# A change to a kernel

A Trainium2 kernel in raw Bass. Each change is traced through the code before it is run; then its result is given, and at the end why.

## The inputs

From the reference program:

~~~python
D_MODEL = 1024
BATCH = 1
SEQ = 256
DEPTH = 2
CHUNK = 64
Q_BLOCK = 128
HEAD_DIM = 64
FOX_HEADS = 8
FOX_DIM = FOX_HEADS * HEAD_DIM
GLA_HEADS = 4
GLA_DK = 64
GLA_DV = 128
GLA_QK = GLA_HEADS * GLA_DK
GLA_V = GLA_HEADS * GLA_DV
GLA_RANK = 16
GLA_TAU = 16.0
MIX_WIDTH = FOX_DIM + GLA_V
IN_COLS = 3 * FOX_DIM + FOX_HEADS + 2 * GLA_QK + 2 * GLA_V + GLA_RANK
S5_GROUP = 16
S5_GROUPS = D_MODEL // S5_GROUP
S5_STATE = 64
D_FF = 2816
N_EXPERTS = 8
TOP_K = 2
EXPERT_FF = 2816
N_EVEN = (DEPTH + 1) // 2
N_ODD = DEPTH // 2
EPS = 1e-6
N_MIXERS = 2
D_PLE = 256
RMS_EPS = 1e-6
SSD_EXPAND = 2
SSD_D_INNER = SSD_EXPAND * D_MODEL
SSD_HEAD_DIM = 64
SSD_HEADS = SSD_D_INNER // SSD_HEAD_DIM
SSD_GROUPS = 8
SSD_D_STATE = 128
SSD_CONV = 5
SSD_CHUNK = 128
SSD_BC = SSD_GROUPS * SSD_D_STATE
SSD_CONV_DIM = SSD_D_INNER + 4 * SSD_BC
SSD_IN_DIM = SSD_D_INNER + SSD_CONV_DIM + 2 * SSD_HEADS
GRID_W = 64
NA_HEAD_DIM = 64
NA_HEADS = D_MODEL // NA_HEAD_DIM
NA_WIN_ROWS = 8
def setup_inputs(seed=0):
    out = dict(first_inputs(seed))
    for name, value in second_inputs(seed + 1).items():
        if name != "x":
            out[name + "_2"] = value
    return out
def setup_inputs(seed=0):
    import zlib
    import numpy as np
    out = dict(_drawn_inputs(seed))
    spreads = {}
    factors = {'e_gla_b2': 8.0,
     'e_gla_norm': 3.807,
     'o_norm_mix': 6.099,
     'o_mod_mix_b': 3.305,
     'o_lam_re': 64.0,
     'o_log_dt': 2.887,
     'o_b_re': 3.283,
     'o_c_re': 2.778,
     'o_c_im': 3.23,
     'ffn1_norm_2': 4.876,
     'mix_norm_2': 2.843,
     'ffn2_norm_2': 7.508,
     'ple_norm_2': 58.613,
     'ple_post_norm_2': 44.857,
     'ssd_d_2': 64.0,
     'ssd_norm_2': 3.977,
     'na_q_norm_2': 28.363,
     'na_k_norm_2': 28.62,
     'na_rpb_2': 64.0,
     'ssd_conv_b_2': 5.815}
    for name, (base, spread) in spreads.items():
        noise = np.random.default_rng([zlib.crc32(name.encode()), seed]).standard_normal(out[name].shape)
        drawn = base * np.exp(spread * noise) if base else spread * noise
        out[name] = __import__('jax').numpy.asarray(drawn.astype(out[name].dtype))
    for name, factor in factors.items():
        out[name] = (out[name] * factor).astype(out[name].dtype)
    return out
~~~

## The kernel

This version passes the check below. Parts that the changes do not touch are left out, as marked.

~~~python
import math
from contextlib import ExitStack
import concourse.bass as bass
from concourse import mybir
F32 = mybir.dt.float32
F32R = mybir.dt.float32r
I32 = mybir.dt.int32
U32 = mybir.dt.uint32
ALU = mybir.AluOpType
ACT = mybir.ActivationFunctionType
P = 128
D = 1024
T = 256
# ... lines 14 to 17 left out
SETS = 3
# ... lines 19 to 38 left out
    def up(self, ins):
        ins.then_inc(self.sem, 1)
        self.n += 1
    def wait(self, eng):
        eng.wait_ge(self.sem, self.v + self.n)
def program(nc, A, out, stages=ORDER):
# ... lines 45 to 62 left out
    store_area, store_area_r = sb_both("store_area", [P, 85 * T])
# ... lines 64 to 72 left out
    route = sb("route", [P, 16, 10])
# ... lines 74 to 80 left out
    ident = sb("ident", [P, P])
# ... lines 82 to 94 left out
    banks = [ctx.enter_context(nc.psum_tensor(f"bank{i}", [P, 512], F32)) for i in range(8)]
    bank_sum, bank_x = banks[7], banks[6]
# ... lines 97 to 118 left out
    bu_ready, bu_turned, turned, scanned, back_c, w_ready, w_used, y_ready, y_read, y_gelu, glu_sig = (
        sem(n) for n in ("bu_ready", "bu_turned", "turned", "scanned", "back_c", "w_ready", "w_used", "y_ready", "y_read",
                         "y_gelu", "glu_sig"))
    (logit_ready, tok_tr, tok_cp, gap_ready, gap_exp, mask_ready, pos_ready, routed, pick_ready, pick_tr, pick_cp, gathered,
     gather_cp, scattered, scatter_read) = (sem(n) for n in (
# ... lines 124 to 133 stand in the diff
    down_freed = sem("down_freed")
    p_in, p_tr, p_cp, post_sq, post_sum, post_std = (sem(n) for n in ("p_in", "p_tr", "p_cp", "post_sq", "post_sum", "post_std"))
    ple_gate = sem("ple_gate")
    high_used = sem("high_used")
    gate_x = sem("gate_x")
# ... lines 139 to 163 left out
    for t, rows in enumerate(ROWS):
# ... lines 165 to 173 left out
    for row, name in ((QN_ROW, "na_q_norm_2"), (KN_ROW, "na_k_norm_2")):
        for half in range(2):
            vec_loads.append((vrows[row:row + 1, 1, 64 * half:64 * half + 64], A[name]))
# ... lines 177 to 194 left out
        for name, needs, vec in ((f"ffn1_{i}", f"ffn1_{i}", "ffn1_norm_2"), (f"mix_{i}", ("ssd_in", "na_in")[i], "mix_norm_2"),
                                 (f"ffn2_{i}", f"ffn2_{i}", "ffn2_norm_2"), (f"ple_{i}", f"ple_{i}", "ple_norm_2")):
# ... lines 197 to 202 left out
        before = dict(even_in="em", even_ffn="ef", s5_in="om", moe="of", final="final", ffn1_0="ffn1_0", ssd_in="mix_0",
                      ffn2_0="ffn2_0", ple_0="ple_0", ffn1_1="ffn1_1", na_in="mix_1", ffn2_1="ffn2_1", ple_1="ple_1")
# ... lines 205 to 220 left out
    def repeat(eng, first, count, body, outer=0):
        done = 0
        if count >= 2 * SETS and first >= SETS:
# ... lines 224 to 227 left out
            done = loops * SETS
        for c in range(done, count):
# ... lines 230 to 232 left out
    has = lambda name: name in stages
# ... lines 234 to 254 left out
    class Attention:
        def __init__(self, first, heads, q, k, v, out, widths, mask, bias):
            self.first, self.heads, self.q, self.k, self.v, self.out = first, heads, q, k, v, out
            self.widths, self.mask, self.bias = widths, mask, bias
# ... lines 259 to 262 left out
    FOX = Attention(0, 8, fox_q, fox_k, fox_v, lambda j: act[:, j, :], (P, T),
                    lambda h, a: causal[:, 1, :] if a == 0 else causal[:, 0:2, :].rearrange("p a t -> p (a t)"),
                    lambda h, a: (ident[0:8, h:h + 1].to_broadcast([8, P]), fox_cum[0:8, 0, 0:T if a else P]))
# ... lines 266 to 286 left out
    prep_banks = (banks[prep_set], banks[prep_set + 1], bank_x, bank_sum)
# ... lines 288 to 293 left out
    pick, pick_w, pick_t = area(16, 2), area(18, 2), area(20, 2)
    ramp1 = area(22, 1)
    xg_r = store_area_r[:, 0:8 * T].rearrange("p (k t) -> p k t", t=T)
    HIGH, LOW = slice(0, P), slice(P, T)
    MOE_HIGH = 23
    HIDDEN = slice(T, 2 * T)
    LOGIT, TOP, TOPI, GATE, CHOSEN, POS, MISC = 0, 2, 4, 6, 8, 10, 12
    NH = 32
    ssd_seg = [[flat2(area(48, 6)), flat2(area(54, 6))], [flat2(hT[:, 0:6, :]), flat2(act[:, 16:22, :])]]
# ... lines 303 to 308 stand in the diff
    d_rows = sb("d_rows", [16, P + 2])
    conv_buf = silu_g[:, :, :].rearrange("p r t -> p (r t)")[:, 0:4 * 260].rearrange("p (j t) -> p j t", t=260)
    na_q, na_k, na_v = area(0, 8), area(8, 8), area(16, 8, D)
    na_bias = flat2(area(24, 24)).rearrange("p (h r c) -> p h r c", h=16, c=64)
    NA = Attention(n_fox, 16, na_q, na_k, na_v, lambda j: act[:, j, :], (T, T),
                   lambda h, a: window[:, :].rearrange("p (b c) -> p b c", b=1).to_broadcast([P, 4, 64]),
# ... lines 315 to 317 left out
    def high_area(first, n):
        return store_area_r[:, first * T:(first + n) * T].rearrange("p (k t) -> p k t", t=T)
    act_hi = high_area(48, KF)
    as_f = lambda ap: ap.bitcast(F32)
# ... lines 322 to 336 left out
    def gate_up_high_pair(u, k):
        at = high_place(u) * T
        return store_area_r[:, at:at + 2 * KD * T].rearrange("p (s k m) -> p s k m", s=2, m=COLS)[:, :, k, :]
    def down_wide(u, rounded=False):
        return (ring_r if rounded else ring)[:, 2 * u.r:2 * u.r + 2, :].rearrange("p s f -> p (s f)").rearrange("p (j m) -> p j m", m=WIDE)
    def down_high_wide(i):
        at = (MOE_HIGH + 22 * (i % 2)) * T
        return store_area_r[:, at:at + 22 * T].rearrange("p (j m) -> p j m", m=WIDE)
# ... lines 345 to 373 left out
    with nc.Block() as block:
        @block.sync
        def _(sp):
# ... lines 377 to 379 left out
            def load(u, s, src):
                kk, m = src.shape[1], src.shape[2]
                sp.dma_start(slot(u, s, kk)[:, :, 0:m], src).then_inc(slot_full[2 * u.r + s], 16)
            def small_loads():
                for dst, src in vec_loads[::2]:
                  sp.dma_start(dst, src).then_inc(vec_in, 16)
                for dst, src in COL_LOADS:
                  sp.dma_start(dst, src).then_inc(cols_in, 16)
# ... lines 388 to 390 left out
                if has("s5_prep"):
                    for n, name in enumerate(("o_lam_re", "o_lam_im")):
# ... lines 393 to 532 left out
        def _(pool):
# ... lines 534 to 540 left out
            fill(ident[:, :], 0.0)
# ... lines 542 to 550 left out
            select(ident[:, :], ALU.not_equal, 1.0, -1, 1)
# ... lines 552 to 571 left out
            def s5_angles():
                pool.wait_ge(s5_cols, 1)
                for c in range(NS // 2):
# ... lines 575 to 579 left out
                    tally.up(nc.gpsimd.tensor_scalar(k, r2, MAGIC, None, ALU.add))
                    tally.wait(pool)
                    tally.up(nc.gpsimd.tensor_scalar(k, k, MAGIC, None, ALU.subtract))
                    tally.wait(pool)
                    nc.gpsimd.tensor_tensor(r2, r2, k, ALU.subtract).then_inc(range_ready, 1)
            def s5_main():
# ... lines 586 to 588 left out
                for i in range(NS + 1):
                    if i < NS:
                        pool.wait_ge(bu_turned, i + 1)
                        t = s5_t[i % 2]
                        nc.gpsimd.tensor_tensor(t[:, 0, 0, :], t[:, 0, 0, :], t[:, 1, 1, :], ALU.add)
                        nc.gpsimd.tensor_tensor(t[:, 0, 1, :], t[:, 0, 1, :], t[:, 1, 0, :], ALU.subtract).then_inc(turned, 1)
                    if i >= 1:
                        j = i - 1
                        pool.wait_ge(scanned, j + 1)
                        if j >= 2:
                            pool.wait_ge(w_used, j - 1)
                        nc.gpsimd.tensor_tensor(s5_u2[j % 2], s5_z[j % 2], s5_sin_t[:, j:j + 1, :].to_broadcast([P, 2, T]), ALU.mult)\
# ... lines 601 to 612 stand in the diff
                        y = arena[:, 2 * j * T:(2 * j + 2) * T].rearrange("p (k t) -> p k t", t=T)
                        nc.gpsimd.tensor_tensor(y, y, act[:, 2 * j:2 * j + 2, :], ALU.mult).then_inc(y_gated, 1)
            for stage in stages:
                if stage == "s5_prep":
                    s5_angles()
# ... lines 618 to 622 left out
        def _(pe):
# ... lines 624 to 627 left out
            for b in range(4):
                for j in range(2):
                    k = 2 * b + j
                    for a in range(2):
                        i = nc.tensor.transpose(banks[b][:, j * T + a * P:j * T + (a + 1) * P],
                                                x_tok[:, a, k * P:(k + 1) * P], ident[:, :])
                i.then_inc(x_tr, 1)
            pe.wait_ge(vec_in, 16 * len(vec_loads))
            for t in range(5):
                n = VEC_ROWS[t]
                i = nc.tensor.transpose((bank_x if t < 4 else bank_sum)[:, (t % 4) * P:(t % 4) * P + n],
                                        vrows[0:n, t, :], ident[0:n, 0:n])
# ... lines 640 to 688 left out
            def mod_sums(u, parts, bank):
                for s in range(2):
                    for t in range(2):
                        i = mm(bank[:, 2 * s + t:2 * s + t + 1], parts[:, s, t * P:(t + 1) * P], ones[:, 0:1],
# ... lines 693 to 845 left out
            def even_mixer():
# ... lines 847 to 888 left out
                for hd in range(4):
                    pe.wait_ge(gla_masked, hd + 1)
# ... lines 891 to 894 left out
                for hd in range(4):
                    pe.wait_ge(gla_sq, hd // 2 + 1)
# ... lines 897 to 948 left out
            def moe():
# ... lines 950 to 1047 left out
                spread = (bank_sum, bank_x, banks[2 * moe_set(1) + 1], banks[2 * moe_set(2) + 1])
                def expert(e, n):
# ... lines 1050 to 1052 left out
                    for s in range(n // P):
                        for a in range(2):
                            i = nc.tensor.transpose(turned[:, s * T + a * P:s * T + (a + 1) * P],
                                                    pick_w[:, a, s * P:(s + 1) * P], ident[:, :])
# ... lines 1057 to 1081 left out
            def ssd():
# ... lines 1083 to 1096 left out
                pe.wait_ge(dt_ready, 1)
                for n, rows in enumerate((run_rows, dt_rows)):
                    for s in range(2):
                        nc.tensor.transpose(bank_x[:, n * P + s * 64:n * P + s * 64 + 64], rows[0:64, 0, s * P:(s + 1) * P],
                                            ident[0:64, 0:64])
                nc.tensor.transpose(bank_x[:, T:T + 16], d_rows[:, 0:P], ident[0:16, 0:16]).then_inc(dt_tr, 1)
                pe.wait_ge(xs_ready, 12)
                pe.wait_ge(dt_cols, 1)
                row_banks = (0, 1, 2, 5)
                def pair(g, n):
                    if n == 0:
                        pe.wait_ge(weights_f, g + 1)
                        pe.wait_ge(weights_b, g + 1)
                    if g >= 1:
                        pe.wait_ge(pair_read, 2 * g - 1 + n)
                    for j in range(2):
                        hd = 2 * n + j
                        o = banks[3 + n][64 * j:64 * j + 64, :]
                        f, b = (ssd_seg[g % 2][d][:, hd * 3 * P:(hd + 1) * 3 * P] for d in range(2))
                        xf, xb = (ssd_x[g % 2][d][:, :, hd * 64:(hd + 1) * 64] for d in range(2))
# ... lines 1117 to 1120 left out
                    i.then_inc(pair_ready, 1)
                for g in range(9):
                    if g < 8:
                        if g >= 1:
                            pe.wait_ge(xdt_ready, g)
                        for s in range(2):
                            for j in range(2):
                                i = nc.tensor.transpose(bank_x[:, s * T + j * P:s * T + (j + 1) * P],
                                                        arena[:, (2 * g + j) * T + s * P:(2 * g + j) * T + (s + 1) * P], ident[:, :])
                        i.then_inc(xs_tr, 1)
                        bf, cf, bb, cb = (arena[:, (16 + 8 * n + g) * T:(17 + 8 * n + g) * T] for n in range(4))
                        if g >= 1:
                            pe.wait_ge(cb_masked, 2 * g)
                        mm(bank_sum[:, 0:T], bf[:, 0:P], cf, start=True, stop=True)
                        mm(bank_sum[:, T:3 * P], bf[:, P:T], cf[:, P:T], start=True, stop=True).then_inc(cb_ready, 1)
                        pe.wait_ge(cb_masked, 2 * g + 1)
                        mm(bank_sum[:, 0:P], bb[:, 0:P], cb[:, 0:P], start=True, stop=True)
                        mm(bank_sum[:, P:3 * P], bb[:, P:T], cb, start=True, stop=True).then_inc(cb_ready, 1)
                        for d in range(2):
# ... lines 1140 to 1150 stand in the diff
                            pair(g - 1, n)
                for k in range(16):
                    if k % 8 == 0:
                        pe.wait_ge(y_sq, k // 8 + 1)
                    i = mm(bank_sum[:, 0:T], ones[:, 0:P], sq[:, k, :] if k < 8 else hT[:, k - 8, :], start=(k == 0), stop=(k == 15))
                i.then_inc(y_sum, 1)
# ... lines 1157 to 1193 left out
            def ple(stage):
                i = int(stage[4])
                pe.wait_ge(p_in, 16 * (i + 1))
                for f in range(2):
                    for a in range(2):
                        ins = nc.tensor.transpose(bank_x[:, f * T + a * P:f * T + (a + 1) * P],
                                                  p_tok[:, a, f * P:(f + 1) * P], ident[:, :])
# ... lines 1201 to 1254 left out
        def _(se):
# ... lines 1256 to 1258 left out
            for dst, src in loads[:6]:
                nc.scalar.dma_start(dst, src).then_inc(vec_in, 16)
            se.wait_ge(c_in, 16)
            activation(csil[:, :], c_raw_cols[:, :], ACT.Silu).then_inc(csil_ready, 1)
            for dst, src in loads[6:]:
                nc.scalar.dma_start(dst, src).then_inc(vec_in, 16)
            def norm(name, meanwhile=None):
# ... lines 1266 to 1277 left out
                activation(std[:, 0:T], bank_sum[:, 0:T], ACT.Sqrt, bias=small[:, 0:1], scale=1.0 / D).then_inc(std_ready, 1)
                if shift:
                    for k in range(KD):
                        se.wait_ge(scaled, KD * n + k + 1)
                        if name == "ef":
                            activation(h_hi[:, k, :], hT[:, k, :], ACT.Identity, bias=shift(k)).then_inc(h_high, 1)
                        else:
                            activation(hT[:, k, :], hT[:, k, :], ACT.Identity, bias=shift(k)).then_inc(h_ready, 1)
# ... lines 1286 to 1357 left out
            def softplus_of_minus_abs(x, p):
# ... lines 1359 to 1362 left out
                activation(x[1], x[1], ACT.Ln, bias=ones[0:p, 0:1]).then_inc(soft_ready, 1)
            def attention(at):
                def exps(h):
                    g = at.first + h
                    se.wait_ge(score_max, g + 1)
                    for a in range(2):
                        ins = activation(probs[:, h % PROBS, at.span(a)], probs[:, h % PROBS, at.span(a)], ACT.Exp,
                                         bias=row_max[:, h % 2, a:a + 1], accum_out=row_sum[:, h % 2, a:a + 1])
# ... lines 1371 to 1388 left out
            def even_mixer():
# ... lines 1390 to 1410 left out
                activation(soft[:, 0:2, :], soft[:, 0:2, :], ACT.Ln, bias=ones[:, 0:1]).then_inc(soft_ready, 1)
# ... lines 1412 to 1414 left out
                activation(gla_qd[:, :, :], gla_qd[:, :, :], ACT.Exp, scale=1.0 / 16.0).then_inc(query_exp, 1)
                def key(i):
# ... lines 1417 to 1419 left out
                    activation(kd, kd, ACT.Exp, scale=-1.0 / 16.0).then_inc(key_exp, 1)
# ... lines 1421 to 1434 left out
            def s5_prep():
                se.wait_ge(prm_in, 48)
                activation(prm(3, 2), prm(2, 2), ACT.Exp).then_inc(s5_dt, 1)
                se.wait_ge(s5_expo, 1)
                activation(prm(6), prm(7), ACT.Exp).then_inc(s5_mag, 1)
                se.wait_ge(s5_red, 1)
                activation(prm(8), prm(5), ACT.Sin)
                activation(prm(9), prm(5), ACT.Sin, scale=0.5).then_inc(s5_sin, 1)
            def s5_tables():
                for c in range(NS // 4):
# ... lines 1445 to 1450 left out
                    activation(r, r, ACT.Sin, scale=-2.0 * PI_IN, bias=small[:, HALF_PI_COL:HALF_PI_COL + 1]).then_inc(tab_ready, 1)
            def s5_in():
                norm("om")
                for step, dst in enumerate((bT, cT)):
# ... lines 1455 to 1460 left out
                    if step == 1:
                        for half in range(2):
                            ins = activation(cT[2][:, 4 * half:4 * half + 4, :].rearrange("p m s -> p (m s)"), prep_banks[half][:, :], ACT.Copy,
                                             scale=-1.0)
# ... lines 1465 to 1475 left out
            def moe():
# ... lines 1477 to 1483 left out
                activation(route[:, MISC:MISC + 2, 1:2], route[:, MISC:MISC + 2, 0:1], ACT.Exp).then_inc(gap_exp, 1)
                se.wait_ge(routed, 1)
                def expert(e, n):
# ... lines 1487 to 1496 left out
                    for j in range(4):
                        se.wait_ge(gathered, e * 4 + (j + 1))
                        src = (banks[(2 * moe_set(0), 2 * moe_set(2), 2 * moe_set(1), 2 * moe_set(0) + 1)[j]] if split else
                               (bank_sum, bank_x)[j % 2])[:, 0:2 * n]
                        activation((xg_r if split else xg)[:, 2 * j:2 * j + 2, 0:n], src.rearrange("p (k t) -> p k t", k=2),
# ... lines 1502 to 1538 left out
                def down_high_parts(i, e):
                    u = Unit(first + GU_UNITS + i, e * 5)
                    se.wait_ge(unit_done, u.at(-1))
                    for s, (j, m) in enumerate(DOWN_PARTS):
# ... lines 1543 to 1549 left out
            def ssd():
# ... lines 1551 to 1553 left out
                activation(small[0:64, 8:9], small[0:64, ALOG_COL:ALOG_COL + 1], ACT.Exp).then_inc(a_exp, 1)
                for g in range(2):
                    ins = activation(d_rows[:, 64 * g:64 * g + 64], d_rows[:, P + g:P + g + 1].to_broadcast([16, 64]), ACT.Copy)
# ... lines 1557 to 1559 left out
                activation(dt_rows[0:64, 0, :], banks[2 * u.r][0:64, 0:T], ACT.Identity, bias=small[0:64, DTB_COL:DTB_COL + 1]).then_inc(evac, 1)
                se.wait_ge(evac, first + 1)
                tally.up(activation(run_rows[0:64, 0, :], dt_rows[0:64, 0, :], ACT.Abs))
                tally.wait(se)
                tally.up(activation(run_rows[0:64, 0, :], run_rows[0:64, 0, :], ACT.Exp, scale=-1.0))
                tally.wait(se)
                activation(run_rows[0:64, 0, :], run_rows[0:64, 0, :], ACT.Ln, bias=ones[0:64, 0:1]).then_inc(dt_soft, 1)
# ... lines 1567 to 1569 left out
                for i in range(13):
# ... lines 1571 to 1575 left out
                        for s in range(2):
                            ins = activation(conv_buf[:, 2 * s:2 * s + 2, 2:2 + T],
                                             banks[2 * u.r + s][:, :].rearrange("p (j t) -> p j t", t=T), ACT.Copy)
                        ins.then_inc(evac, 1)
                    if i >= 1:
# ... lines 1581 to 1590 stand in the diff
                        se.wait_ge(pair_ready, 16)
                    activation(flat((sq, hT)[half][:, :, :]), arena[:, 8 * half * T:8 * (half + 1) * T], ACT.Square).then_inc(y_sq, 1)
                se.wait_ge(y_sum, 1)
                activation(std[:, 0:T], bank_sum[:, 0:T], ACT.Sqrt, bias=small[:, 0:1], scale=1.0 / 2048).then_inc(y_std, 1)
            def load_biases():
                for half, low in ((0, -2), (1, -3)):
                    for i in range(6):
                        src = bass.AP(tensor=A["na_rpb_2"].tensor, offset=(low + i + 7) * 31 + 15 - 63,
                                      ap=[[1, 64], [15 * 31, 16], [1, 64]])
                        nc.scalar.dma_start(na_bias[64 * half:64 * half + 64, :, i, :], src).then_inc(rpb_in, 16)
            def na():
                norm("mix_1", meanwhile=load_biases)
                first = base["na_in"]
                def roots(n):
# ... lines 1605 to 1607 left out
                    for j in range(2):
                        ins = activation(std[:, j * 2 * T:(j + 1) * 2 * T], banks[6 + j][:, :], ACT.Sqrt, bias=small[:, 0:1], scale=1.0 / 64)
# ... lines 1610 to 1627 left out
            def ple(stage):
                i = int(stage[4])
                nc.scalar.dma_start(p_tok, A["p_2"][i, 0].rearrange("(a p) m -> p a m", p=P)).then_inc(p_in, 16)
                def turned():
                    se.wait_ge(p_tr, i + 1)
                    activation(flat(pT), bank_x[:, :], ACT.Copy).then_inc(p_cp, 1)
# ... lines 1634 to 1638 left out
                def gate(c):
                    u = Unit(base[stage] + 2 + c)
                    se.wait_ge(unit_done, u.at(1))
                    for s, done in ((0, ple_gate), (1, evac)):
                        activation(flat(act[:, 4 * c + 2 * s:4 * c + 2 * s + 2, :]), banks[2 * u.r + s][:, :], ACT.Sigmoid).then_inc(done, 1)
                gate(0)
                se.wait_ge(post_sum, i + 1)
                activation(std[:, 0:T], bank_sum[:, 0:T], ACT.Sqrt, bias=small[:, 0:1], scale=1.0 / D).then_inc(post_std, 1)
# ... lines 1647 to 1673 left out
        def _(ve):
# ... lines 1675 to 1680 left out
            def vectors_in():
                ve.wait_ge(vec_tr, 1)
                for t in range(5):
                    n = VEC_ROWS[t]
                    i = nc.vector.tensor_copy(vc[:, t, 0:n], (bank_x if t < 4 else bank_sum)[:, (t % 4) * P:(t % 4) * P + n])
# ... lines 1686 to 1715 left out
            def products_in_place(u, before, rows=range(KD)):
                w = lambda k: ring[:, 2 * u.r:2 * u.r + 2, k * COLS:(k + 1) * COLS]
                for k in rows:
# ... lines 1719 to 1722 left out
                    else:
                        ve.wait_ge(mod_dve, before + k)
                        nc.vector.scalar_tensor_tensor(out=w(0), in0=w(k), scalar=csil[:, k:k + 1], in1=w(0),
                                                       op0=ALU.mult, op1=ALU.add).then_inc(mod_dve, 1)
# ... lines 1727 to 1730 left out
            def mod_out(u, m, i, bank):
                ve.wait_ge(unit_done, u.at(1))
                col = i * 4
                dst, bias = ((mods[:, m, col:col + 4], vc[:, 2, 24 * m + col:24 * m + col + 4]) if isinstance(i, int) else
                             (mods[:, m, bass.ds(col, 4)], vc[:, 2, bass.ds(col + 24 * m, 4)]))
                nc.vector.tensor_tensor(dst, bank[:, 0:4], bias, ALU.add).then_inc(evac, 1)
            def mod_gain(m, last):
# ... lines 1738 to 1740 left out
                nc.vector.scalar_tensor_tensor(out=gains[:, m, :], in0=mods[:, m, KD:2 * KD], scalar=1.0,
                                               in1=vcol(name, 0, KD), op0=ALU.add, op1=ALU.mult).then_inc(mod_ready, 1)
# ... lines 1743 to 1755 left out
            def even_ffn():
# ... lines 1757 to 1766 left out
                for k in range(KD):
                    ve.wait_ge(h_high, k + 1)
                    nc.vector.scalar_tensor_tensor(out=h_lo[:, k, :], in0=hT[:, k, :], scalar=shift(k), in1=as_f(h_hi[:, k, :]),
                                                   op0=ALU.add, op1=ALU.subtract).then_inc(h_low, 1)
# ... lines 1771 to 1782 left out
            def add_to_x(u, i, gate):
                x = xT[:, 2 * i:2 * i + 2, :].rearrange("p k t -> p (k t)")
                if not callable(gate):
                    nc.vector.scalar_tensor_tensor(out=x, in0=banks[u.r * 2][:, :], scalar=gate, in1=x,
                                                   op0=ALU.mult, op1=ALU.add).then_inc(evac, 1)
# ... lines 1788 to 1796 left out
            def low_part(u, s, kk, high, before):
                ve.wait_ge(w_high, before + (s + 1))
                nc.vector.tensor_tensor(slot(u, s, kk, rounded=True), slot(u, s, kk), as_f(high), ALU.subtract).then_inc(w_low, 1)
            def ffn(stage, name, gate):
# ... lines 1801 to 1807 left out
                def hidden(i):
# ... lines 1809 to 1812 left out
                    nc.vector.tensor_tensor(low, pair, as_f(high), ALU.subtract).then_inc(act_low, 1)
# ... lines 1814 to 1824 left out
                for k in range(KD):
                    ve.wait_ge(h_high, EVEN_H + KD * n + k + 1)
                    nc.vector.tensor_tensor(h_lo[:, k, :], hT[:, k, :], as_f(h_hi[:, k, :]), ALU.subtract).then_inc(h_low, 1)
# ... lines 1828 to 1868 left out
            def even_mixer():
# ... lines 1870 to 1944 left out
                nc.vector.tensor_tensor(mods[:, 2, :], bank_sum[:, 0:24], vc[:, 2, 48:72], ALU.add).then_inc(evac, STAGE_UNITS["mod_om"])
# ... lines 1946 to 1994 left out
            def s5_in():
# ... lines 1996 to 2023 left out
                for i in range(NS + 3):
                    if i < NS:
# ... lines 2026 to 2029 left out
                        nc.vector.tensor_tensor(s5_t[i % 2], both.to_broadcast([P, 2, 2, T]),
                                                s5_table[:, :, i:i + 1, :].to_broadcast([P, 2, 2, T]), ALU.mult).then_inc(bu_turned, 1)
# ... lines 2032 to 2045 left out
                    if i >= 6 and (i - 6) % 4 == 0:
                        m = (i - 6) // 4
                        ve.wait_ge(w_used, 4 * m + 4)
                        nc.vector.scalar_tensor_tensor(out=act[:, 8 + m, :], in0=act[:, m, :], scalar=vcol("o_d_skip", m),
                                                       in1=banks[3 + m % 3][:, 0:T], op0=ALU.mult, op1=ALU.add).then_inc(y_read, 1)
# ... lines 2051 to 2063 left out
            def moe():
# ... lines 2065 to 2078 left out
                vec.tensor_tensor(rt(MISC, slice(0, 1)), rt(TOP, slice(1, 2)), rt(TOP, slice(0, 1)), ALU.subtract).then_inc(gap_ready, 1)
# ... lines 2080 to 2099 left out
                vec.tensor_copy(route[:, MISC, 4:5], route[:, MISC, 0:1]).then_inc(mask_ready, 1)
# ... lines 2101 to 2105 left out
                def picks(e):
                    for a in range(2):
                        pos, w = route[:, POS + a, bass.ds(e, 1)], route[:, GATE + a, bass.ds(e, 1)]
# ... lines 2109 to 2111 left out
                tally.up(vec.tensor_copy(route[:, MISC, 5:6], route[:, MISC, 0:1]))
                tally.wait(ve)
                vec.tensor_copy(route[:, MISC, 6:7], route[:, MISC, 0:1]).then_inc(routed, 1)
                picks(0)
                for i in range(3):
                    tally.wait(ve)
                    vec.tensor_copy(route[:, MISC, 7:8], route[:, MISC, 0:1]).then_inc(hid_low, 1)
                    if i < 2:
                        tally.up(vec.tensor_copy(route[:, MISC, 8:9], route[:, MISC, 0:1]))
# ... lines 2121 to 2123 left out
                def down_low_parts(i, e):
                    u = Unit(first + GU_UNITS + i, e * 5)
                    for s, (j, m) in enumerate(DOWN_PARTS):
                        ve.wait_ge(w_high, slots_before("moe", e * 15 + (GU_UNITS + i)) + (s + 1))
                        vec.tensor_tensor(down_wide(u, rounded=True)[:, j:j + m, :], down_wide(u)[:, j:j + m, :],
                                          as_f(down_high_wide(i)[:, j:j + m, :]), ALU.subtract).then_inc(w_low, 1)
                def hidden_low(u, i, e):
                    ve.wait_ge(hid_high, e * GU_UNITS + (i + 1))
                    pair = act_r[:, 2 * i:2 * i + 2, :] if isinstance(i, int) else act_r[:, bass.ds(i * 2, 2), :]
                    vec.tensor_tensor(pair[:, :, LOW], banks[2 * u.r + 1][:, 0:T].rearrange("p (k t) -> p k t", k=2),
                                      as_f(pair[:, :, HIGH]), ALU.subtract).then_inc(hid_low, 1)
                def units_128(e):
                    for j in range(4):
                        ve.wait_ge(gather_cp, e * 4 + (j + 1))
                        src = banks[(2 * moe_set(0), 2 * moe_set(2), 2 * moe_set(1), 2 * moe_set(0) + 1)[j]][:, 0:T]
                        vec.tensor_tensor(xg_r[:, 2 * j:2 * j + 2, LOW], src.rearrange("p (k t) -> p k t", k=2),
                                          as_f(xg_r[:, 2 * j:2 * j + 2, HIGH]), ALU.subtract).then_inc(xg_low, 1)
# ... lines 2141 to 2157 left out
                def expert(e, n):
# ... lines 2159 to 2169 left out
                    for j in range(4):
                        ve.wait_ge(scattered, e * 4 + (j + 1))
                        spread = (bank_sum, bank_x, banks[2 * moe_set(1) + 1], banks[2 * moe_set(2) + 1])
                        for t in range(2):
                            m = 2 * j + t
                            ins = vec.scalar_tensor_tensor(out=xT[:, m, :], in0=spread[j][:, t * T:(t + 1) * T],
                                                           scalar=mods[:, 3, 16 + m:17 + m], in1=xT[:, m, :], op0=ALU.mult, op1=ALU.add)
# ... lines 2177 to 2179 left out
            def ssd():
# ... lines 2181 to 2185 left out
                dt, run = dt_rows[0:64, 0, :], run_rows[0:64, 0, :]
                tally.up(vec.tensor_scalar(dt, dt, 0.0, None, ALU.max))
                tally.wait(ve)
                tally.up(vec.tensor_tensor(dt, dt, run, ALU.add))
                tally.wait(ve)
                step = std[0:64, 2 * T:3 * T]
                tally.up(vec.tensor_scalar(step, dt, small[0:64, 8:9], -1.0, ALU.mult, ALU.mult))
# ... lines 2193 to 2199 stand in the diff
                ins.then_inc(pads, 1)
                for i in range(12):
                    ve.wait_ge(evac, first + 6 + i)
                    for tap in range(5):
                        if tap:
                            tally.wait(ve)
                        for t in range(4):
                            j = 4 * i + t
                            out, src = arena[:, j * T:(j + 1) * T], conv_buf[:, t, tap:tap + T]
                            if tap == 0:
                                ins = vec.tensor_scalar(out, src, conv_col(0, j), vcol("ssd_conv_b_2", j), ALU.mult, ALU.add)
                            else:
                                ins = vec.scalar_tensor_tensor(out=out, in0=src, scalar=conv_col(tap, j), in1=out,
                                                               op0=ALU.mult, op1=ALU.add)
                            if tap < 4:
                                tally.up(ins)
# ... lines 2216 to 2222 stand in the diff
                    for n in range(2):
                        ve.wait_ge(pair_ready, 2 * g + n + 1)
                        k = 2 * g + n
                        x = arena[:, k * T:(k + 1) * T]
                        vec.scalar_tensor_tensor(out=x, in0=x, scalar=d_cols[:, k:k + 1], in1=banks[3 + n][:, 0:T],
                                                 op0=ALU.mult, op1=ALU.add).then_inc(pair_read, 1)
                for g in range(8):
                    ve.wait_ge(xs_tr, g + 1)
                    for d in range(2):
                        for s in range(2):
                            ins = vec.tensor_tensor(
                                ssd_x[g % 2][d][:, s, :].rearrange("p (h f) -> p h f", h=4),
                                bank_x[:, s * T:(s + 1) * T].rearrange("p (h f) -> p h f", h=4),
                                dt_cols_t[:, s, 32 * d + 4 * g:32 * d + 4 * g + 4].rearrange("p (h a) -> p h a", a=1)
                                .to_broadcast([P, 4, 64]), ALU.mult)
                    ins.then_inc(xdt_ready, 1)
                    for d in range(2):
# ... lines 2240 to 2266 stand in the diff
                tally.wait(ve)
                for k in range(16):
                    y = arena[:, k * T:(k + 1) * T]
                    vec.scalar_tensor_tensor(out=y, in0=y, scalar=vcol("ssd_norm_2", k), in1=rs[:, 0:T], op0=ALU.mult,
                                             op1=ALU.mult).then_inc(y_normed, 1)
# ... lines 2272 to 2284 left out
            def add_out(u, i, gate):
                ve.wait_ge(unit_done, u.at(1))
                for s in range(2):
                    for t in range(2):
                        m = 4 * i + 2 * s + t
                        ins = nc.vector.scalar_tensor_tensor(
                            out=xT[:, m, :], in0=banks[2 * u.r + s][:, t * T:(t + 1) * T],
                            scalar=gate(m) if callable(gate) else gate, in1=xT[:, m, :], op0=ALU.mult, op1=ALU.add)
# ... lines 2293 to 2299 left out
            def ple(stage):
# ... lines 2301 to 2310 left out
                for c in range(2):
                    for s in range(2):
# ... lines 2313 to 2319 left out
                        ins = nc.vector.tensor_tensor(xT[:, k:k + 2, :], xT[:, k:k + 2, :], act[:, 8 + k:10 + k, :], ALU.add)
# ... lines 2321 to 2382 left out
~~~

## The check

Each version is built for the chip and then run in the instruction-level simulator with its race detector on. The run must end, and the outputs must be finite and agree with the reference within bounds. A version can fail by a data race, a semaphore race, a deadlock, NaN or inf, wrong values, a read of memory that it has not written, or a refusal by the build. The simulator fills memory that was never written with NaN and refuses most reads of bytes that still belong to an earlier tile.

## Change 1, to the kernel above

~~~diff
--- before.py
+++ after.py
@@ -124,10 +124,10 @@
         "logit_ready", "tok_tr", "tok_cp", "gap_ready", "gap_exp", "mask_ready", "pos_ready", "routed", "pick_ready",
         "pick_tr", "pick_cp", "gathered", "gather_cp", "scattered", "scatter_read"))
     (dt_x, dt_soft, dt_ready, a_exp, dt_tr, dt_cols, pads, conv_in, conv_done, xs_ready, xs_tr, xdt_ready, cb_ready, cb_masked,
-     rows_ready, rows_read, seg_ready, decay_exp, weights_f, weights_b, pair_ready, pair_read, y_gated, y_sq, y_sum, y_std,
+     rows_ready, decay_exp, weights_f, weights_b, pair_ready, pair_read, y_gated, y_sq, y_sum, y_std,
      y_normed) = (sem(n) for n in (
         "dt_x", "dt_soft", "dt_ready", "a_exp", "dt_tr", "dt_cols", "pads", "conv_in", "conv_done", "xs_ready", "xs_tr",
-        "xdt_ready", "cb_ready", "cb_masked", "rows_ready", "rows_read", "seg_ready", "decay_exp", "weights_f", "weights_b",
+        "xdt_ready", "cb_ready", "cb_masked", "rows_ready", "decay_exp", "weights_f", "weights_b",
         "pair_ready", "pair_read", "y_gated", "y_sq", "y_sum", "y_std", "y_normed"))
     rpb_in, qk_raw, qk_sq, qk_sum, qk_std, qk_ready = (
         sem(n) for n in ("rpb_in", "qk_raw", "qk_sq", "qk_sum", "qk_std", "qk_ready"))
@@ -303,6 +303,8 @@
     ssd_cb = [[t[:, 3 * P * d:3 * P * (d + 1)] for d in range(2)] for t in (std, rs)]
     ssd_x = [[flat2(sq[:, 4 * b + 2 * d:4 * b + 2 * d + 2, :]).rearrange("p (s f) -> p s f", s=2) for d in range(2)] for b in range(2)]
     run_rows, dt_rows = area(60, 1), area(61, 1)
+    run_parts = store_area_r[:, 63 * T:64 * T]
+    row_pick = store_area_r[:, 64 * T:64 * T + 64]
     run_cols = flat2(area(62, 1))[:, 0:P].rearrange("p (s r) -> p s r", s=2)
     dt_cols_t = flat2(area(62, 1))[:, P:2 * P].rearrange("p (s r) -> p s r", s=2)
     d_cols = small[:, 16:32]
@@ -601,12 +603,6 @@
                             .then_inc(w_ready, 1)
             def ssd():
                 for g in range(9):
-                    if g < 8:
-                        pool.wait_ge(decay_exp, 2 * g + 2)
-                        pool.wait_ge(cb_masked, 2 * g + 2)
-                        seg = ssd_seg[g % 2][1].rearrange("p (h t) -> p h t", h=4)
-                        cb = ssd_cb[g % 2][1].rearrange("p (a t) -> p a t", a=1).to_broadcast([P, 4, 3 * P])
-                        nc.gpsimd.tensor_tensor(seg, seg, cb, ALU.mult).then_inc(weights_b, 1)
                     if g >= 1:
                         j = g - 1
                         pool.wait_ge(pair_read, 2 * j + 2)
@@ -1140,11 +1136,11 @@
                             for n in range(2):
                                 q = 2 * d + n
                                 if g >= 1:
-                                    pe.wait_ge(rows_read, 4 * (g - 1) + q + 1)
+                                    pe.wait_ge(decay_exp, 4 * (g - 1) + q + 1)
                                 for j in range(2):
                                     r = 32 * d + 4 * g + 2 * n + j
-                                    i = mm(banks[row_banks[q]][:, j * T:(j + 1) * T], ident[0:64, r:r + 1].to_broadcast([64, P]),
-                                           run_rows[0:64, 0, :], start=True, stop=True)
+                                    i = mm(banks[row_banks[q]][:, j * T:(j + 1) * T], row_pick[:, r:r + 1].to_broadcast([P, P]),
+                                           run_parts, start=True, stop=True)
                                 i.then_inc(rows_ready, 1)
                     if g >= 1:
                         for n in range(2):
@@ -1581,10 +1577,23 @@
                         se.wait_ge(conv_done, i)
                         t = arena[:, 4 * (i - 1) * T:4 * i * T]
                         activation(t, t, ACT.Silu).then_inc(xs_ready, 1)
+                se.wait_ge(dt_cols, 1)
                 for g in range(8):
+                    if g >= 2:
+                        se.wait_ge(pair_ready, 2 * (g - 2) + 2)
                     for d in range(2):
-                        se.wait_ge(seg_ready, 2 * g + d + 1)
-                        activation(ssd_seg[g % 2][d], ssd_seg[g % 2][d], ACT.Exp).then_inc(decay_exp, 1)
+                        for n in range(2):
+                            se.wait_ge(rows_ready, 4 * g + 2 * d + n + 1)
+                            for j in range(2):
+                                hd = 2 * n + j
+                                r = 32 * d + 4 * g + hd
+                                seg = ssd_seg[g % 2][d][:, hd * 3 * P:(hd + 1) * 3 * P]
+                                row = banks[(0, 1, 2, 5)[2 * d + n]][:, j * T:(j + 1) * T]
+                                parts = ((0, seg[:, 0:T], row), (1, seg[:, T:3 * P], row[:, P:T])) if d == 0 else \
+                                    ((0, seg[:, 0:P], row[:, 0:P]), (1, seg[:, P:3 * P], row))
+                                for s, o, src in parts:
+                                    ins = activation(o, src, ACT.Exp, bias=run_cols[:, s, r:r + 1])
+                            ins.then_inc(decay_exp, 1)
                 for half in range(2):
                     se.wait_ge(y_gated, 4 * half + 4)
                     if half == 0:
@@ -2193,7 +2202,12 @@
                 tally.wait(ve)
                 tally.up(vec.tensor_tensor_scan(run, ones[0:64, :], step, 0.0, ALU.mult, ALU.add))
                 tally.wait(ve)
-                vec.tensor_tensor(run_rows[32:64, 0, :], step[32:64, :], run_rows[32:64, 0, :], ALU.subtract).then_inc(dt_ready, 1)
+                tally.up(vec.tensor_tensor(row_pick, ident[:, 0:64], ident[:, 64:P], ALU.add))
+                tally.up(vec.tensor_tensor(run_rows[32:64, 0, :], step[32:64, :], run_rows[32:64, 0, :], ALU.subtract))
+                tally.wait(ve)
+                tally.up(vec.tensor_copy(run_parts[0:64, :], run))
+                tally.wait(ve)
+                vec.tensor_tensor(run_parts[64:P, :], run, as_f(run_parts[0:64, :]), ALU.subtract).then_inc(dt_ready, 1)
                 ve.wait_ge(evac, first + 5)
                 for side in (0, 2 + T):
                     ins = vec.memset(conv_buf[:, :, side:side + 2], 0.0)
@@ -2216,7 +2230,7 @@
                     ins.then_inc(conv_done, 1)
                 ve.wait_ge(dt_tr, 1)
                 tally.up(vec.tensor_copy(dt_cols_t, bank_x[:, P:2 * P].rearrange("p (s r) -> p s r", s=2)))
-                tally.up(vec.tensor_copy(run_cols, bank_x[:, 0:P].rearrange("p (s r) -> p s r", s=2)))
+                tally.up(vec.tensor_scalar(run_cols, bank_x[:, 0:P].rearrange("p (s r) -> p s r", s=2), -1.0, None, ALU.mult))
                 vec.tensor_copy(d_cols, bank_x[:, T:T + 16]).then_inc(dt_cols, 1)
                 ve.wait_ge(dt_cols, 1)
                 def read_pairs(g):
@@ -2240,27 +2254,13 @@
                         ve.wait_ge(cb_ready, 2 * g + d + 1)
                         vec.tensor_tensor(ssd_cb[g % 2][d], bank_sum[:, 0:3 * P],
                                           (upper, lower)[d][:, :, :].rearrange("p a t -> p (a t)"), ALU.mult).then_inc(cb_masked, 1)
-                    for d in range(2):
-                        for n in range(2):
-                            ve.wait_ge(rows_ready, 4 * g + 2 * d + n + 1)
-                            for j in range(2):
-                                hd = 2 * n + j
-                                r = 32 * d + 4 * g + hd
-                                seg = ssd_seg[g % 2][d][:, hd * 3 * P:(hd + 1) * 3 * P]
-                                row = banks[(0, 1, 2, 5)[2 * d + n]][:, j * T:(j + 1) * T]
-                                parts = ((0, seg[:, 0:T], row), (1, seg[:, T:3 * P], row[:, P:T])) if d == 0 else \
-                                    ((0, seg[:, 0:P], row[:, 0:P]), (1, seg[:, P:3 * P], row))
-                                for s, o, src in parts:
-                                    ins = vec.tensor_scalar(o, src, run_cols[:, s, r:r + 1], 0.0, ALU.subtract, ALU.min)
-                            ins.then_inc(rows_read, 1)
-                        ve.wait_ge(rows_read, 4 * g + 2 * d + 2)
-                        vec.tensor_copy(route[:, MISC, 8:9], d_cols[:, 0:1]).then_inc(seg_ready, 1)
                     if g >= 1:
                         read_pairs(g - 1)
-                    ve.wait_ge(decay_exp, 2 * g + 1)
-                    seg = ssd_seg[g % 2][0].rearrange("p (h t) -> p h t", h=4)
-                    cb = ssd_cb[g % 2][0].rearrange("p (a t) -> p a t", a=1).to_broadcast([P, 4, 3 * P])
-                    vec.tensor_tensor(seg, seg, cb, ALU.mult).then_inc(weights_f, 1)
+                    for d, done in enumerate((weights_f, weights_b)):
+                        ve.wait_ge(decay_exp, 4 * g + 2 * d + 2)
+                        seg = ssd_seg[g % 2][d].rearrange("p (h t) -> p h t", h=4)
+                        cb = ssd_cb[g % 2][d].rearrange("p (a t) -> p a t", a=1).to_broadcast([P, 4, 3 * P])
+                        vec.scalar_tensor_tensor(out=seg, in0=seg, scalar=1.0, in1=cb, op0=ALU.min, op1=ALU.mult).then_inc(done, 1)
                 read_pairs(7)
                 ve.wait_ge(y_std, 1)
                 tally.up(vec.reciprocal(rs[:, 0:T], std[:, 0:T]))
~~~

### Trace

1. The hunks, in order.
 - Semaphores: `rows_read` and `seg_ready` are dropped.
 - Views: `run_parts` is block 63 of `store_area_r`, and `row_pick` is 64 columns of block 64.
 - Pool: the `weights_b` multiply goes, with its waits on `decay_exp` and `cb_masked, 2 * g + 2`.
 - PE: the row matmul now uses `row_pick` and `run_parts` over 128 partitions, and waits on `decay_exp`.
 - ScalarE: it waits on `dt_cols`, `pair_ready` and `rows_ready`, then applies Exp from banks 0, 1, 2, 5 with bias `run_cols`; `decay_exp` now counts 4 per group.
 - VectorE setup: it writes `row_pick` and `run_parts`, and negates `run_cols`.
 - VectorE loop: subtraction and clamp go; both directions get min-then-multiply, incrementing `weights_f` and `weights_b`.

2. Do the dropped names leave a use? The pe use of `rows_read` is replaced, and the ScalarE and VectorE uses of both names are removed. Tuple and string list lose the same two entries in the same place. This closes.

3. Do blocks 63 and 64 overlap live data? `ssd_seg[0]` is blocks 48 to 59, `run_rows` 60, `dt_rows` 61, the column views 62. Block 64 ends at 65 of 85. `act_hi` covers 48 to 69, but the printed uses belong to feed-forward stages; `ssd_seg` already overwrites its range here. Printed lines show no live conflict.

4. Who writes the new operands before the PE reads them? `row_pick` and the upper `run_rows` subtraction each go through `tally.up`, then `tally.wait(ve)`. `run_parts[0:64]` is written and waited, then `run_parts[64:P]` is written with `.then_inc(dt_ready, 1)`. The PE has `pe.wait_ge(dt_ready, 1)` before its row loop. All 128 partitions are written. The last subtraction's two SBUF inputs both start at partition 0, so quadrants agree.

5. Is the row value right? `row_pick[p, r]` is 1 where p mod 64 equals r, since two halves of the identity are added. The contraction gives high[r] + low[r], the split used elsewhere through `as_f`. Output is 256 columns at `j * T`, j = 0, 1, within one 512-word bank. The sign also fits: bias is minus the column, so Exp receives row minus column. Values hold.

6. Is `run_cols` visible to ScalarE? It is written before the `d_cols` copy that raises `dt_cols`, and ScalarE waits `dt_cols, 1`. VectorE is a strict FIFO by the Trainium skill's PSUM page, and the printed consumer of `dt_cols_t` already relies on the same later increment. Ordered.

7. Row banks: at g = 0 no wait applies. At g = 1, q = 0 the PE waits `decay_exp` 1, raised after both j reads of bank 0. At g = 7, q = 3 it waits 4*6+3+1 = 28, the last increment of group 6. ScalarE waits `rows_ready` 1 up to 32, raised on the second matmul of each pair. PE writes and ScalarE reads of one bank therefore cannot overlap.

8. Seg reuse: at g = 2 ScalarE waits `pair_ready` 2, both pairs of group 0; at g = 7 it waits 12, both pairs of group 5. These cover the PE's last reads of the slot. `hT` at g = 1 is behind `rows_ready`, later on the PE queue than the projection that read it.

9. Is there a cycle? PE at g issues rows(g) after `decay_exp` of g-1, then pair(g-1) after `weights_f` and `weights_b` equal g. VectorE gave those in group g-1, after `decay_exp` 4(g-1)+4. ScalarE at g needs pair(g-2), issued in PE trip g-1. VectorE's `read_pairs(g - 1)` needs pair(g-1), reached after rows(g) with no dependence on weights(g). Each edge points backwards; the loop runs to its end.

10. Does removing the clamp before Exp matter? For masked positions row minus column is positive and Exp may grow large, even to inf if the difference exceeds about 88. The new `op0=ALU.min` with 1.0 turns either into 1 before multiplication by a masked zero, so no inf times zero forms. Whether an intermediate inf arises depends on decay sizes whose base draw is not printed.

11. Now `ssd_cb`. VectorE writes `ssd_cb[g % 2][d]` with `.then_inc(cb_masked, 1)`, then itself reads it as `in1`. What orders the write before the read? For d = 0 at g = 0: the PE does `pe.wait_ge(cb_masked, 2 * g + 1)`, i.e. 1, before the second product and hence before its rows. Rows raise `rows_ready`, ScalarE raises `decay_exp`, and VectorE waits `decay_exp` 2. That is a complete chain.

12. For d = 1 at g = 0: the write raises `cb_masked` to 2. Who waits for 2? Pool did, in the deleted `pool.wait_ge(cb_masked, 2 * g + 2)`. The PE waits for 2 only at g = 1, through `pe.wait_ge(cb_masked, 2 * g)`. VectorE's wait before the read is `decay_exp` 4, coming from rows q = 3 of group 0, which the PE issues after seeing only `cb_masked` 1. So no path leads from the second write to the read.

13. Could another wait cover it? At g = 3 VectorE also waits `pair_ready` in `read_pairs(2)`; pair(2) needs weights of group 2 and older `pair_read` values, all earlier than the write of `ssd_cb[1][1]`. `decay_exp` 16 depends on PE rows after `cb_masked` 7, whereas the write raises 8. At g = 7, the write raises 16 and the chain has 15. The gap exists in every group.

14. Does queue order suffice? The Trainium skill's VectorE page says the drain does not make a same-engine read-after-write safe and that the compiler treats it as needing a semaphore. It also reports that one intervening VectorE op removed the measured staleness, and the d = 0 multiply does intervene; that is an observation, not an order. The kernel's own printed habit (`tally.up`, `tally.wait(ve)`, `ve.wait_ge(dt_cols, 1)`) places a wait at such dependencies.

15. Weighing: banks, seg slots, counts and values hold. The unordered write and read of `ssd_cb[g % 2][1]` is independent of data and schedule, so it ranks above a possible intermediate inf. The forecast is a data race on that buffer in group 0, with the residual doubt that the detector may accept VectorE order with an operation between.

Verdict before the run: it fails with a data race (chance of passing: 27 in 100).

### Result

The version produced NaN or inf.

~~~text
NonfiniteError: dt.float32@bank1_set:[[512, 128], [1, 256]]_acted has 3111 nonfinite elements, 9.4940185546875%
~~~

## Trying a fix

Step 10 found this risk. The 3111 nonfinite values out of 128 x 256 lie in the `ACT.Exp` result from `bank1`, the `d == 0`, `n == 1` rows. `ALU.min` comes too late, so the exponent must be clamped before Exp, for both directions.

~~~diff
--- before.py
+++ after.py
@@ -1593,6 +1593,9 @@
                                     ((0, seg[:, 0:P], row[:, 0:P]), (1, seg[:, P:3 * P], row))
                                 for s, o, src in parts:
-                                    ins = activation(o, src, ACT.Exp, bias=run_cols[:, s, r:r + 1])
-                            ins.then_inc(decay_exp, 1)
+                                    ins = activation(o, src, ACT.Relu, bias=run_cols[:, s, r:r + 1], scale=-1.0)
+                            tally.up(ins)
+                            tally.wait(se)
+                            pair = ssd_seg[g % 2][d][:, 2 * n * 3 * P:(2 * n + 2) * 3 * P]
+                            activation(pair, pair, ACT.Exp, scale=-1.0).then_inc(decay_exp, 1)
                 for half in range(2):
                     se.wait_ge(y_gated, 4 * half + 4)
@@ -2231,5 +2234,5 @@
                 ve.wait_ge(dt_tr, 1)
                 tally.up(vec.tensor_copy(dt_cols_t, bank_x[:, P:2 * P].rearrange("p (s r) -> p s r", s=2)))
-                tally.up(vec.tensor_scalar(run_cols, bank_x[:, 0:P].rearrange("p (s r) -> p s r", s=2), -1.0, None, ALU.mult))
+                tally.up(vec.tensor_copy(run_cols, bank_x[:, 0:P].rearrange("p (s r) -> p s r", s=2)))
                 vec.tensor_copy(d_cols, bank_x[:, T:T + 16]).then_inc(dt_cols, 1)
                 ve.wait_ge(dt_cols, 1)
@@ -2259,4 +2262,5 @@
                     for d, done in enumerate((weights_f, weights_b)):
                         ve.wait_ge(decay_exp, 4 * g + 2 * d + 2)
+                        ve.wait_ge(cb_masked, 2 * g + d + 1)
                         seg = ssd_seg[g % 2][d].rearrange("p (h t) -> p h t", h=4)
                         cb = ssd_cb[g % 2][d].rearrange("p (a t) -> p a t", a=1).to_broadcast([P, 4, 3 * P])
~~~

`ACT.Relu` of column minus row is never negative, so Exp with `scale=-1.0` stays at most 1. `tally` orders the in-place read, and `decay_exp` still follows the bank reads. The `cb_masked` wait closes the gap of step 12, which the NaN stop could have hidden, and it counts only earlier increments. Remaining doubts are the accuracy of `run_parts` and another hidden race; a pass is likely. Chance of passing: 84 in 100.

The patched version passed the check.

The pass confirms that bounding the exponent on both directions removes the inf; the patched version was not run on a chip. It keeps the subtraction on ScalarE, but adds a second pass and a `tally` wait, and returns `run_cols` to its positive sign. `decay_exp` frees the bank only after Exp, though Relu reads it last. The later `ALU.min` is now redundant, and the `cb_masked` wait was not tested alone. The message names only a forward bank, so whether the backward direction also needs the clamp was not tested either.

## Why change 1 failed

The stated check lists "NaN or inf" among its failures, and the run shows that it applies to an activation's result on the way as well as to the outputs. Before the change, `0.0, ALU.subtract, ALU.min` kept every Exp input at or below zero, masked positions included.

On a chip the later min would likely turn +inf into 1 before the masked zero multiplies it, so only the checker objects; this is read from the code and was not run.

The trace in hindsight. Step 10 is true as far as it goes, but it stopped short. It saw that "Exp may grow large, even to inf", then let `op0=ALU.min` settle the final value and left the intermediate to unprinted draws. Step 15 is the one that went wrong: it ranked the inf below the race and forecast a data race. The sizes are not printed, but the unbounded instruction was, and the check's list names inf beside its demand on the outputs.

Steps 12 and 13 recount correctly: the d = 1 `ssd_cb` write raises `cb_masked` to 2g + 2, and no wait on the path to its VectorE read covers that value. The first run stopped on the inf and reported no race, and the patched version adds `ve.wait_ge(cb_masked, 2 * g + d + 1)` together with the clamp. Whether the detector would object to the gap was therefore not tested. For d = 0 the new wait is spare, since the chain of step 11 already orders that read.

To carry over. When a change moves a clamp from before an Exp to after it, check the Exp's own output on masked positions as well as the final product, if the check rejects inf on the way.
